# A change to a kernel

A Trainium2 kernel in raw Bass. Each change is traced through the code before it is run; then its result is given, and at the end why.

## The inputs

From the reference program:

~~~python
D_MODEL = 1024
BATCH = 1
SEQ = 256
DEPTH = 2
HEAD_DIM = 64
ATT_HEADS = D_MODEL // HEAD_DIM
ATT_WIDTH = ATT_HEADS * HEAD_DIM
ROT_DIM = HEAD_DIM // 4
ROPE_THETA = 500000.0
DILATED_PATTERNS = ((128, 1), (512, 4), (2048, 16))
MAX_REACH = 2048
Q_BLOCK = 128
SSM_WIDTH = D_MODEL // 2
SSM_GROUP = 16
SSM_GROUPS = SSM_WIDTH // SSM_GROUP
SSM_STATE = 64
POOL_WIDTH = 2 * D_MODEL
POOL_WINDOWS = (2, 4, 8, 16)
POOL_GROUP = POOL_WIDTH // len(POOL_WINDOWS)
EVEN_IN = 4 * ATT_WIDTH + 2 * SSM_WIDTH
EVEN_OUT = ATT_WIDTH + SSM_WIDTH
ODD_IN = 2 * POOL_WIDTH
N_EVEN = (DEPTH + 1) // 2
N_ODD = DEPTH // 2
RMS_EPS = 1e-6
RET_HEAD_DIM = 128
RET_WIDTH = D_MODEL // 2
RET_HEADS = RET_WIDTH // RET_HEAD_DIM
HGRN_HEAD_DIM = 128
HGRN_WIDTH = D_MODEL - RET_WIDTH
HGRN_HEADS = HGRN_WIDTH // HGRN_HEAD_DIM
MIX_WIDTH = RET_WIDTH + HGRN_WIDTH
IN_WIDTHS = [RET_WIDTH] * 4 + [HGRN_WIDTH] * 5
IN_COLS = sum(IN_WIDTHS)
RET_CHUNK = 128
HGRN_CHUNK = 64
ROPE_BASE = 10000.0
def setup_inputs(seed=0):
    out = dict(first_inputs(seed))
    for name, value in second_inputs(seed + 1).items():
        if name != "x":
            out[name + "_2"] = value
    return out
def setup_inputs(seed=0):
    import zlib
    import numpy as np
    out = dict(_drawn_inputs(seed))
    spreads = {}
    factors = {'ssm_a_re': 8.0,
     'ssm_glu_b': 5.917,
     'norm1_g_2': 2.822,
     'ret_norm_g_2': 6.363,
     'hgrn_norm_g_2': 6.573,
     'lower_bounds_2': 8.0,
     'norm2_g_2': 4.292,
     'final_norm_g_2': 2.832}
    for name, (base, spread) in spreads.items():
        noise = np.random.default_rng([zlib.crc32(name.encode()), seed]).standard_normal(out[name].shape)
        drawn = base * np.exp(spread * noise) if base else spread * noise
        out[name] = __import__('jax').numpy.asarray(drawn.astype(out[name].dtype))
    for name, factor in factors.items():
        out[name] = (out[name] * factor).astype(out[name].dtype)
    return out
~~~

## The kernel

This version passes the check below. Parts that the changes do not touch are left out, as marked.

~~~python
from contextlib import ExitStack
import math
import numpy as np
import concourse.bass as bass
from concourse import mybir
F32 = mybir.dt.float32
F32R = mybir.dt.float32r
U8 = mybir.dt.uint8
ALU = mybir.AluOpType
ACT = mybir.ActivationFunctionType
X = mybir.AxisListType.X
P = 128
S = 256
D = 1024
NT = S // P
DC = D // P
HEADS, HD = 16, 64
# ... lines 18 to 21 left out
SB = S // SL
# ... lines 23 to 26 left out
NE, CAP, FF = 16, 32, 1024
# ... lines 28 to 36 left out
VEC = {}
# ... lines 38 to 45 left out
CON = {}
# ... lines 47 to 58 left out
    mult = (d <= 128).astype(float) + ((d % 4 == 0) & (d <= 512)) + ((d % 16 == 0) & (d <= 2048))
# ... lines 60 to 97 left out
class Chain:
    def __init__(self, eng, sem):
        self.eng, self.sem, self.n = eng, sem, 0
    def go(self, ins):
        self.n += 1
        ins.then_inc(self.sem, 1)
    def settle(self):
        self.eng.wait_ge(self.sem, self.n)
    def link(self, ins):
        self.go(ins)
        self.settle()
def build(nc, a, out):
    with ExitStack() as ctx:
        def sb(name, shape, dt=F32):
            return ctx.enter_context(nc.sbuf_tensor(name, shape, dt))
        def sem(name):
            return ctx.enter_context(nc.semaphore(name))
        WORK = 17920
        shared = [("ring", [P, RING, SLOT]), ("xs", [P, NT, D]), ("xT", [P, DC, S]), ("work", [P, WORK])]
        with ExitStack() as names:
            ring, xs, xT, work = [names.enter_context(nc.sbuf_tensor(n, shape, F32)) for n, shape in shared]
        ring_r, xs_r, xT_r, work_r = [sb(n + "_parts", shape, F32R) for n, shape in shared]
        x = sb("x", [P, NT, D])
        row = sb("row", [P, D])
        vec = sb("vec", [P, NVEC])
        con = sb("con", [P, NCON])
        ssq = sb("ssq", [P, NT])
        std = sb("std", [P, NT])
        rstd = sb("rstd", [P, NT])
        DP = [ctx.enter_context(nc.psum_tensor(f"dense{i}", [P, 2, 512], F32)) for i in range(2)]
        WB = [ctx.enter_context(nc.psum_tensor(f"bank{i}", [P, 512], F32)) for i in range(4)]
        def vc(name, c=None):
            lo, hi = VEC[name]
            return vec[:, lo:hi] if c is None else vec[:, lo + c:lo + c + 1]
        def cn(name):
            lo, hi = CON[name]
# ... lines 134 to 170 left out
        eps = sb("eps", [P, 1])
# ... lines 172 to 176 left out
        scale = area(15872, "p (h i n) -> p h i n", h=2, i=NT, n=P)
# ... lines 178 to 202 left out
        x_lo2 = work_r[:, 4096:6144].rearrange("p (c i s) -> p c i s", c=DC, i=NT)
# ... lines 204 to 238 left out
        stat = sb("stat", [P, 8, 8])
# ... lines 240 to 271 left out
        unit_done = sem("unit_done")
# ... lines 273 to 301 left out
        def slot_of(u, parts=None):
            _, k, n = units[u]
            of = lambda mem, t, at=0: mem[:, ring_slot(t), at:at + k * n].rearrange("p (k n) -> p k n", k=k)
# ... lines 305 to 321 left out
        x_in = [sem(f"x_in{i}") for i in range(NT)]
        vec_in = sem("vec_in")
        bmat_in = sem("bmat_in")
        cmat_in = sem("cmat_in")
        pool_in = sem("pool_in")
        row_in = sem("row_in")
        act_own, dve_own, pool_own = sem("act_own"), sem("dve_own"), sem("pool_own")
# ... lines 329 to 335 stand in the diff
        eps_set = sem("eps_set")
        gated = sem("gated")
        pv_done = sem("pv_done")
        rope_done = sem("rope_done")
        frac_ready = sem("frac_ready")
        phi_ready = sem("phi_ready")
        bpow_ready = sem("bpow_ready")
# ... lines 343 to 373 left out
        out_sent = sem("out_sent")
# ... lines 375 to 418 left out
        final_done = sem("final_done")
# ... lines 420 to 424 left out
        def _(sp):
            sp.dma_start(vec[:], a["vectors"]).then_inc(vec_in, 16)
            for i in range(NT):
                sp.dma_start(x[:, i, :], a["x"][0][i * P:(i + 1) * P, :]).then_inc(x_in[i], 16)
            sp.dma_start(con[:], a["constants"]).then_inc(small_in, 16)
            def load(u):
                src, k, n = units[u]
                if free_at(place[u]):
                    sp.wait_ge(unit_done, free_at(place[u]))
                sp.dma_start(slot_of(u), src).then_inc(landed[slot_no[u]], 16)
            for u in range(FIRST2[0]):
                load(u)
            for l in range(2):
# ... lines 438 to 441 left out
                def load_moe(e, j, turn=None):
                    u = MOE[l] + j
                    s = slot_no[u]
                    if turn is not None:
                        sp.wait_ge(unit_done, turn * (6 * TURN_E) + (u - WHEEL + 1))
                    elif j >= WHEEL:
                        sp.wait_ge(unit_done, u - WHEEL + 1)
                    elif s >= RING:
                        sp.wait_ge(gm_sb, 4 * (l + 1))
                    else:
                        sp.wait_ge(unit_done, free_at(place[u]))
# ... lines 453 to 459 left out
                        dst = slot_mem(s).rearrange("p (q n) -> p q n", q=2)
                    sp.dma_start(dst, src).then_inc(landed[s], 16)
                for j in range(6 * TURN_E):
                    load_moe(j // 6, j)
                with sp.Fori(1, NE // TURN_E) as turn:
                    for j in range(6 * TURN_E):
# ... lines 466 to 474 stand in the diff
            g = nc.gpsimd
            gp.wait_ge(x_in[0], 16)
            gp.dma_start(b_rows, a["ssm_b"].rearrange("p (c f n) -> p c f n", c=4, f=2)).then_inc(bmat_in, 16)
            lo, hi = VEC["ssm_d"]
            for i in range(SL):
                gp.dma_start(skip[32 * i:32 * i + 32, :].rearrange("p (j c) -> p j c", j=4),
                             a["vectors"][:, lo:hi].rearrange("(j m) c -> m j c", j=4)).then_inc(skip_in, 16)
            gp.wait_ge(xt_ps, 4)
            gp.dma_start(cmat, a["ssm_c"].rearrange("p (f t m) -> p f t m", f=2, t=SSM_TILES)).then_inc(cmat_in, 16)
            for w, t in enumerate((q_tok, k_tok)):
                gp.wait_ge(dense_out, 3 + 2 * w)
                hv = t.rearrange("p i (h c) -> p i h c", c=HD)
                for i in range(NT):
                    x1, x2 = hv[:, i, :, 0:8], hv[:, i, :, 8:16]
                    cc = cn("rope_c").rearrange("p (i c) -> p i c", i=NT)[:, i:i + 1, :].to_broadcast([P, HEADS, 8])
                    ss = cn("rope_s").rearrange("p (i c) -> p i c", i=NT)[:, i:i + 1, :].to_broadcast([P, HEADS, 8])
# ... lines 491 to 495 left out
                    g.tensor_tensor(x1, t4[0], t4[1], ALU.subtract).then_inc(rope_done, 1)
                    g.tensor_tensor(x2, t4[2], t4[3], ALU.add).then_inc(rope_done, 1)
                    gp.wait_ge(rope_done, 4 * w + 2 * i + 2)
            def high_part(u):
                gp.wait_ge(landed[slot_no[u]], 16 * count_in[u])
                gp.wait_ge(unit_done, free_at(high_place[u]))
                g.tensor_copy(slot_of(u, True)[0], slot_of(u)).then_inc(pool_hi_done, 1)
            gp.wait_ge(ssm_done, 1)
            gp.dma_start(row[:], a["post_norm"][0:1, :].partition_broadcast(P)).then_inc(row_in, 16)
            own.link(g.tensor_copy(gs_hi, gsT))
            g.tensor_tensor(gs_lo, gsT, gs_hi.bitcast(F32), ALU.subtract).then_inc(gs_lo_done, 1)
# ... lines 507 to 510 left out
            gp.wait_ge(x_ready, 2)
            gp.dma_start(row[:], a["post_norm"][1:2, :].partition_broadcast(P)).then_inc(row_in, 16)
            gp.wait_ge(x_ready, 4)
            n_rot = 0
            for l in range(2):
                for w, t in enumerate((rq_tok, rk_tok)):
                    gp.wait_ge(dense_out, 26 + 11 * l + 7 + w)
                    hv = t.rearrange("p i (h c) -> p i h c", c=RD)
                    for i in range(NT):
# ... lines 520 to 527 left out
                        g.tensor_tensor(x1, t4[0], t4[1], ALU.subtract).then_inc(rot_done, 1)
                        g.tensor_tensor(x2, t4[2], t4[3], ALU.add).then_inc(rot_done, 1)
# ... lines 530 to 532 left out
                with gp.Fori(0, NE) as e:
                    gp.wait_ge(csel_sb, e + (NE * l + 1))
                    gp.wait_ge(gt_ps, e + ((NE + 1) * l + 1))
                    for i in range(NT):
                        g.tensor_tensor(wsel[:, i], csel[:, i:i + 1, :].to_broadcast([P, 4, CAP]),
                                        aff[:, i, bass.ds(e, 1)].unsqueeze(2).to_broadcast([P, 4, CAP]),
                                        ALU.mult).then_inc(wsel_sb, 1)
            gp.wait_ge(rot_done, n_rot)
            gp.dma_start(row[:], a["final_norm_g_2"].rearrange("(o n) -> o n", o=1).partition_broadcast(P)).then_inc(row_in, 16)
        @block.scalar
        def _(act):
            own = Chain(act, act_own)
            s = nc.scalar
            def load_sqrt():
                own.link(s.activation(warm[:], eps[:], ACT.Sqrt))
            def rms(i, src):
                own.link(s.activation(xs[:, i, :], src, ACT.Square, accum_out=ssq[:, i:i + 1]))
# ... lines 550 to 563 stand in the diff
            def t_out(u, dst, c0, func=ACT.Copy, d=None):
                act.wait_ge(unit_done, u + 1)
                s.activation(dst[:, c0:c0 + 4, :], DP[u % 2 if d is None else d][:].rearrange("p b (c s) -> p (b c) s", c=2),
                             func).then_inc(dense_out, 1)
            act.wait_ge(vec_in, 16)
            s.activation(small[:, 1, :], vc("log_dt"), ACT.Exp).then_inc(tiny, 1)
            act.wait_ge(tiny, 1)
# ... lines 571 to 573 left out
            for i in range(NT):
                act.wait_ge(x_in[i], 16)
                rms(i, x[:, i, :])
# ... lines 577 to 581 left out
            s.activation(small[:, 8:10, :], small[:, 8:10, :], ACT.Sin, scale=TURN).then_inc(tiny, 1)
# ... lines 583 to 585 left out
            for k in range(2):
                act.wait_ge(bmat_ps, 1)
                s.activation(bmat[:, 8 * k:8 * k + 8].rearrange("p t f m -> p (t f m)"), WB[k][:], ACT.Copy).then_inc(bmat_sb, 1)
            act.wait_ge(xT_ready, 4)
            s.activation(x0_hi, xT[:], ACT.Copy).then_inc(x_hi_done, 1)
            def sincos(c):
                act.wait_ge(frac_ready, 2)
                angle = cs[:, :, 4 * SB * c:4 * SB * (c + 1)]
                s.activation(angle, angle, ACT.Sin, scale=TURN).then_inc(cs_ready, 1)
            def blocks_in(j):
                act.wait_ge(u_ps, 1)
                s.activation(u_blocks.rearrange("p (c j) b -> p j c b", j=4)[:, j],
                             WB[j][:, 0:S].rearrange("p (c b) -> p c b", c=4), ACT.Copy).then_inc(u_sb, 1)
            def bpow_transposed(k):
                act.wait_ge(bt_ps, k + 1)
                both = bass.AP(tensor=cs.tensor, offset=B_AT + 2 * k * P, ap=[[WORK, P], [2048, 2], [P, 2], [1, P]])
                s.activation(both, WB[2 + k % 2][:].rearrange("p (f t n) -> p f t n", f=2, t=2), ACT.Copy).then_inc(bt_sb, 1)
# ... lines 603 to 606 left out
            def tokens_out(i):
                act.wait_ge(yt_ps, 1)
                s.activation(yg.rearrange("p c (b i) -> p i c b", i=SL)[:, i],
                             WB[i][:, 0:S].rearrange("p (c b) -> p c b", c=4), ACT.Copy).then_inc(yg_ready, 1)
            def exps(n):
                for h in (2 * n, 2 * n + 1):
                    act.wait_ge(sc_max, 2 * h + 2)
                    e = esc[:, h % 2]
                    s.activation(e[:, 0:1, :], e[:, 0:1, :], ACT.Exp, scale=-1.0, bias=nmax[:, h, 0:1],
                                 accum_out=esum[:, h, 0:1]).then_inc(sc_exp, 1)
                    s.activation(e[:, 1:3, :], e[:, 1:3, :], ACT.Exp, scale=-1.0, bias=nmax[:, h, 1:2],
                                 accum_out=esum[:, h, 1:2]).then_inc(sc_exp, 1)
            def high_part(u):
                act.wait_ge(landed[slot_no[u]], 16 * count_in[u])
                if high_place[u] > place[u] and free_at(high_place[u]):
                    act.wait_ge(unit_done, free_at(high_place[u]))
                s.activation(slot_of(u, True)[0], slot_of(u), ACT.Copy).then_inc(hi_done, 1)
            act.wait_ge(unit_done, 1)
            s.activation(u_steps, DP[0][:].rearrange("p z (c b i) -> p (z c) i b", c=2, i=SL), ACT.Copy).then_inc(dense_out, 1)
# ... lines 626 to 663 left out
            for c in range(4):
                s.activation(sg[:, c, :], DP[0][:, c // 2, (c % 2) * S:(c % 2 + 1) * S], ACT.Sigmoid,
                             bias=vc("glu_b", c)).then_inc(dense_out, 1)
# ... lines 667 to 698 left out
            s.activation(lbt[:, 2, :], lbt[:, 0, :], ACT.Sigmoid, scale=-1.0).then_inc(lb_sig, 1)
            for l in range(2):
# ... lines 701 to 706 left out
                for d in range(2):
                    high_part(u + 4 + d)
                    act.wait_ge(unit_done, u + d + 3)
                    z = DP[d][:].rearrange("p b (c s) -> p (b c) s", c=2)
                    s.activation(decays[:, 1 - d], z, ACT.Sigmoid).then_inc(dense_out, 1)
                    s.activation(k2[:, d], z, ACT.Sigmoid, scale=-1.0).then_inc(dense_out, 1)
                def mixed_keys(n):
                    half = 1 << (n - 1)
# ... lines 715 to 718 left out
                    s.activation(kmix[n % 2].rearrange("p (m r n) -> p m r n", r=2, n=half),
                                 bass.AP(tensor=q2.tensor, offset=K2_AT, ap=dims), ACT.Copy).then_inc(km_ready, 1)
# ... lines 721 to 734 left out
                for j in range(NT):
                    own.link(s.activation(rtmp[:], WB[2 + j][:], ACT.Square, scale=RD ** -0.5,
                                          accum_out=stat[:, 0, j:j + 1]))
                s.activation(stat[:, 1, 0:2], stat[:, 0, 0:2], ACT.Sqrt, scale=1.0 / 512, bias=eps[:]).then_inc(head_std, 1)
                tok_out(u + 6, rv_tok, 0, d=0)
                for w, t in enumerate((rqT, rkT)):
                    act.wait_ge(rt_ps, 2 * l + w + 1)
                    for b in range(2):
                        s.activation(t[:, 2 * b:2 * b + 2, :], WB[b][:].rearrange("p (c s) -> p c s", c=2),
                                     ACT.Copy).then_inc(rt_sb, 1)
# ... lines 745 to 749 left out
                for j in range(NT):
                    for h in range(RH):
                        own.link(s.activation(rtmp[:, 0:P], WB[2 + j][:, h * P:(h + 1) * P], ACT.Square,
                                              accum_out=stat[:, 2, 4 * j + h:4 * j + h + 1]))
                t_out(u + 8, rgT, 0, ACT.Silu, d=0)
                s.activation(stat[:, 3, :], stat[:, 2, :], ACT.Sqrt, scale=1.0 / RD, bias=eps[:]).then_inc(head_std, 1)
                load_sqrt()
                for i in range(NT):
                    act.wait_ge(x_ready, 5 + 6 * l + i)
# ... lines 759 to 761 left out
                for i in range(NT):
                    s.activation(affe[:, i, :], WB[0][:, NE * i:NE * i + NE], ACT.Exp, scale=rstd[:, i:i + 1],
                                 bias=stat[:, 5, i:i + 1], accum_out=stat[:, 6, i:i + 1]).then_inc(lg_exp, 1)
                with act.Fori(0, NE) as e:
                    act.wait_ge(unit_done, e * 6 + (MOE[l] + 4))
                    s.activation(sgate, WB[0][:, 0:256], ACT.Silu).then_inc(sg_sb, 1)
                    act.wait_ge(gt_ps, e + ((NE + 1) * l + 2))
                    s.activation(wselT, WB[1][:, 256:512].rearrange("p (i s) -> p i s", i=NT), ACT.Copy).then_inc(gt_sb, 1)
                    act.wait_ge(ht_ps, e + (NE * l + 1))
                    s.activation(hidT, WB[2][:, 0:256].rearrange("p (b c) -> p b c", b=2), ACT.Copy).then_inc(ht_sb, 1)
                load_sqrt()
                for i in range(NT):
                    act.wait_ge(x_ready, 6 + 6 * l + 2 * (i + 1))
                    rms(i, x[:, i, :])
        @block.vector
        def _(dve):
            own = Chain(dve, dve_own)
# ... lines 779 to 792 stand in the diff
                    dve.wait_ge(xt_ps, count["xt"])
# ... lines 794 to 816 stand in the diff
                return small[:, n, :]
            dve.wait_ge(vec_in, 16)
            dve.wait_ge(tiny, 2)
            own.link(tt(sm(3), vc("log_dt"), sm(2), ALU.subtract))
            own.link(stt(sm(3), sm(3), 1.0, sm(1), ALU.add, ALU.mult))
            tt(sm(4), vc("a_re"), sm(3), ALU.mult).then_inc(tiny_v, 1)
            own.link(tt(sm(7), vc("a_im"), sm(3), ALU.mult))
            own.link(ts(sm(10), sm(7), 1.0 / (2 * math.pi), None, ALU.mult))
            own.link(ts(sm(11), sm(10), ROUND, None, ALU.add))
            own.link(ts(sm(11), sm(11), -ROUND, None, ALU.add))
            own.link(stt(sm(12), sm(11), -6.28125, sm(7), ALU.mult, ALU.add))
            own.link(stt(sm(12), sm(11), -(2 * math.pi - 6.28125), sm(12), ALU.mult, ALU.add))
            ts(sm(0), sm(12), 1.0 / (2 * math.pi), None, ALU.mult).then_inc(phi_ready, 1)
            dve.wait_ge(phi_ready, 1)
            own.link(ts(sm(8), sm(0), 0.25, None, ALU.add))
            own.go(ts(sm(10), sm(8), ROUND, None, ALU.add))
            own.link(ts(sm(11), sm(0), ROUND, None, ALU.add))
            own.link(ts(small[:, 10:12, :], small[:, 10:12, :], -ROUND, None, ALU.add))
            own.link(tt(sm(8), sm(8), sm(10), ALU.subtract))
            tt(sm(9), sm(0), sm(11), ALU.subtract).then_inc(tiny_v, 1)
# ... lines 837 to 860 left out
            v.memset(stat[:, 7, 0:1], 0.0).then_inc(bpow_ready, 1)
# ... lines 862 to 886 left out
            v.memset(stat[:, 7, 0:1], 0.0).then_inc(cpow_ready, 1)
# ... lines 888 to 896 left out
            tt(cs[:, 1, :], cs[:, 1, :], nearest[1], ALU.subtract).then_inc(frac_ready, 1)
            own.settle()
            tt(cs[:, 0, :], cs[:, 0, :], nearest[0], ALU.subtract).then_inc(frac_ready, 1)
            dve.wait_ge(frac_ready, 2)
            tt(steps, sm(2).unsqueeze(2).to_broadcast([P, SSM_TILES, SB]),
               cn("not_first").unsqueeze(1).to_broadcast([P, SSM_TILES, SB]), ALU.mult).then_inc(dve_own, 1)
# ... lines 903 to 928 left out
            def low_part(u, quarter=None):
# ... lines 930 to 933 left out
                hi, lo = slot_of(u, True)
# ... lines 935 to 1021 left out
            for g, more in enumerate(((24, 25), (), (26,), ())):
# ... lines 1023 to 1026 left out
                for c in range(4):
                    ins = stt(gT[:, 4 * g + c, :], d[:, c // 2, (c % 2) * S:(c % 2 + 1) * S], vc("pscale", 4 * g + c),
# ... lines 1029 to 1037 left out
            for l in range(2):
# ... lines 1039 to 1056 left out
                def pick(n):
                    dve.wait_ge(lv_ps, 9 * l + n + 1)
                    for tl in range(NT):
                        src = WB[2 * (n % 2) + tl][:].rearrange("p (h t) -> p h t", h=RH)
                        if n == 0:
                            ins = v.tensor_copy(pairs[:, tl], src)
                        elif n == LEVELS:
                            ins = v.tensor_copy(cross[:, tl], src)
                        else:
                            m = masks[:, n:n + 1, :].to_broadcast([P, RH, P])
                            ins = v.copy_predicated(pairs[:, tl], m, src)
                        ins.then_inc(lv_sb, 1)
                view = lambda at, dims: bass.AP(tensor=q2.tensor, offset=at, ap=[[WORK, P]] + dims)
                def operands(n):
                    half = 1 << (n - 2)
# ... lines 1072 to 1116 left out
                def merge(k):
                    gain, gate = ((f"ret_{l}", rgT), (f"hgrn_{l}", hgT))[k]
                    for b in range(2):
# ... lines 1120 to 1126 left out
                        tt(m_lo[:, both, :], mT[:, both, :], m_hi[:, both, :].bitcast(F32), ALU.subtract).then_inc(gm_sb, 1)
                dve.wait_ge(dense_out, DO + 10)
# ... lines 1129 to 1132 left out
                for j in range(NT):
                    tt(mix[:, j, 0:512].rearrange("p (h n) -> p h n", h=RH), WB[2 + j][:].rearrange("p (h n) -> p h n", h=RH),
                       stat[:, 3, 4 * j:4 * j + 4].unsqueeze(2).to_broadcast([P, RH, P]), ALU.mult).then_inc(mix_tok, 1)
                dve.wait_ge(dense_out, DO + 11)
                merge(0)
                for i in range(NT):
                    if i == 0:
                        dve.wait_ge(tile0_ps, 3 + l)
                    else:
                        dve.wait_ge(unit_done, MOE[l])
                    tt(x[:, i, :], x[:, i, :], DP[i][:].rearrange("p b n -> p (b n)"), ALU.add).then_inc(x_ready, 1)
# ... lines 1144 to 1149 left out
                stt(stat[:, 5, 0:2], stat[:, 4, 0:2], -1.0, rstd[:], ALU.mult, ALU.mult).then_inc(lg_max, 1)
                dve.wait_ge(lg_exp, 2 * (l + 1))
                own.link(v.reciprocal(stat[:, 6, 2:4], stat[:, 6, 0:2]))
                tt(aff, affe, stat[:, 6, 2:4].unsqueeze(2).to_broadcast([P, NT, NE]), ALU.mult).then_inc(aff_sb, 1)
# ... lines 1154 to 1175 left out
                def expert_out(e):
                    dve.wait_ge(unit_done, e * 6 + (MOE[l] + 6))
                    v.tensor_copy(ye, WB[3][:, 0:256]).then_inc(ye_sb, 1)
                def choose(e, first=False):
                    if not first:
                        dve.wait_ge(wsel_sb, e * 2 + 2 * NE * l)
                    tt(csel, slot[:, :, bass.ds(e, 1)].to_broadcast([P, NT, CAP]),
                       cn("slots").unsqueeze(1).to_broadcast([P, NT, CAP]), ALU.is_equal).then_inc(csel_sb, 1)
# ... lines 1184 to 1196 left out
                expert_out(NE - 2)
                expert_input(NE - 1)
                hidden(NE - 1)
                expert_out(NE - 1)
                dve.wait_ge(sc_y, NE * (l + 1))
                for i in range(NT):
                    for b in range(2):
# ... lines 1204 to 1215 stand in the diff
                stt(xs[:, i, :], x[:, i, :], rstd[:, i:i + 1], row[:], ALU.mult, ALU.mult).then_inc(final_done, 1)
        @block.tensor
        def _(pe):
            mm, tr = nc.tensor.matmul, nc.tensor.transpose
            def arrived(u):
                if u in SPLIT:
# ... lines 1222 to 1232 left out
            def token_unit(u, act_T, d, slots=()):
# ... lines 1234 to 1245 left out
                last.then_inc(unit_done, 1)
            def t_unit(u, act_T, d, slots=()):
# ... lines 1248 to 1261 left out
                last.then_inc(unit_done, 1)
            def rows_unit(u, act_T, first, last_unit, slots=()):
                w = slot_of(u, u in SPLIT)
                arrived(u)
                for i in range(NT):
                    for n in range(2):
                        ahead(slots, 2 * i + n)
                        for k in range(4):
                            if u in SPLIT:
                                last = products(DP[i][:, n, :], [t[k][:, i * P:(i + 1) * P] for t in act_T],
                                                [t[:, k, 512 * n:512 * n + 512] for t in w], first and k == 0,
                                                last_unit and k == 3)
# ... lines 1274 to 1289 stand in the diff
                    last.then_inc(xt_ps, 1)
            def tile_in_xT():
                count["xT"] += 2
                pe.wait_ge(xT_ready, count["xT"])
            pe.wait_ge(small_in, 16)
            for i in range(NT):
                transpose_x(i)
            tile_in_xT()
            tile_in_xT()
# ... lines 1299 to 1306 left out
            def blocks(_):
                pe.wait_ge(dense_out, 1)
# ... lines 1309 to 1352 left out
            def outputs(c):
# ... lines 1354 to 1359 left out
                for t in tiles_of(c):
                    o, at = WB[2 + c % 2][:, SB * (t % 4):SB * (t % 4) + SB], SB * (t % 4)
# ... lines 1362 to 1399 left out
            def turned(n):
# ... lines 1401 to 1409 left out
            def values(n):
                pe.wait_ge(et_sb, 2 * n + 2)
                for i, j, k, start, stop in ((0, 0, 0, True, True), (1, 0, 1, True, False), (1, 1, 2, False, True)):
                    for h in range(2):
                        r, at = slice(64 * h, 64 * h + 64), (2 * n + h) * HD
# ... lines 1415 to 1420 left out
            def at(step, n):
                return lambda: step(n)
# ... lines 1423 to 1425 left out
            for m in range(1, 11):
                if m > 1:
                    pe.wait_ge(dense_out, read_out[m - 2])
# ... lines 1429 to 1442 left out
            pe.wait_ge(dense_out, 14)
# ... lines 1444 to 1452 left out
            def pooled(g):
                pe.wait_ge(dense_out, 16 + g + 1)
# ... lines 1455 to 1465 left out
            for g in range(4):
                if g >= 2:
                    pe.wait_ge(dense_out, 16 + g - 1)
                if g == 1:
                    pe.wait_ge(dense_out, 16)
                token_unit(14 + g, (xT_r, x_lo), DP[g % 2], [[], [at(pooled, g - 1)], [], []] if g else
                           [[], [at(transpose_x, 1)], [tile_in_xT], []])
            for g in range(4):
                pe.wait_ge(dense_out, 16 + 4 + g - 1)
                t_unit(18 + g, (xT_r, x_lo), DP[g % 2], [[], [at(pooled, 3)], [], []] if g == 0 else ())
            for g in range(4):
                if g < 2:
                    pe.wait_ge(dense_out, 16 + 8 - 1 + g)
# ... lines 1479 to 1481 left out
                c = slice(4 * g, 4 * g + 4)
                t_unit(22 + g, (mix_hi[:, c, :], mix_lo[:, c, :].rearrange("p c (i s) -> p c i s", i=NT)), DP[g % 2])
            pe.wait_ge(gated, 12)
            for n in range(4):
                pe.wait_ge(g_lo_done, n + 1)
                rows_unit(26 + n, [[t[:, 4 * n + c, :] for c in range(4)] for t in (g_hi, g_lo)], n == 0, n == 3,
# ... lines 1488 to 1497 stand in the diff
                        pe.wait_ge(km_ready, (LEVELS - 1) * l + n)
                    if n >= 2:
                        pe.wait_ge(lv_sb, 18 * l + 2 * (n - 1))
                    for tl in range(NT):
                        for h in range(RH):
                            o = WB[2 * (n % 2) + tl][:, h * P:(h + 1) * P]
# ... lines 1504 to 1509 left out
                            else:
                                half = 1 << (n - 1)
# ... lines 1512 to 1543 left out
                def ret_out(h):
                    if h == 0:
                        pe.wait_ge(mix_tok, 4 * l + 2)
                        pe.wait_ge(dense_out, DO + 9)
# ... lines 1548 to 1561 left out
                                          mix[:, i, ch * P:(ch + 1) * P], ident)
                        last.then_inc(gm_ps, 1)
                read_out = (1, 2, 4, 6, 7, 8, 9, 10, 11)
                ahead_of = {4: [[], [], [at(level, 0)], [at(level, 1)]],
                            5: [[at(level, 2)], [at(level, 3)], [at(level, 4)], [at(level, 5)]],
                            6: [[at(level, 6)], [at(level, 7)], [at(level, 8)], [hgrn_out]],
# ... lines 1568 to 1577 stand in the diff
                        token_unit(u + n, xs[:].rearrange("p i (c s) -> p c i s", c=DC), DP[n % 2], ahead_of.get(n, ()))
                        continue
                    (token_unit if n in (0, 4, 5, 6) else t_unit)(u + n, (xT_r, x_lo2), DP[n % 2], ahead_of.get(n, ()))
                pe.wait_ge(dense_out, DO + 11)
                for n in range(2):
                    pe.wait_ge(gm_sb, 4 * l + 2 * (n + 1))
                    chunks = range(4 - 4 * n, 8 - 4 * n)
                    rows_unit(OUT2[l] + n, [[t[:, c, :] for c in chunks] for t in (m_hi, m_lo)], n == 0, n == 1,
                              [[], [], [at(mix_transposes, 0)], []] if n == 0 else ())
                pe.wait_ge(router_in, 32)
                for i in range(NT):
                    pe.wait_ge(x_ready, 5 + 6 * l + i)
                    transpose_rows(x, i)
                    tile_in_xT()
                    for k in range(DC):
                        last = mm(WB[0][:, NE * i:NE * i + NE], xT[:, k, i * P:(i + 1) * P], wr[:, l, k, :], start=k == 0,
                                  stop=k == DC - 1)
# ... lines 1595 to 1599 left out
                pe.wait_ge(zero_set, l + 2)
                yb = [DP[r // 2][:, r % 2, :] for r in range(4)]
                for r in range(4):
                    last = mm(yb[r], zeros, xT[:, 0:2, :].rearrange("p c s -> p (c s)"), start=True, stop=True)
                    if r >= 2:
                        last.then_inc((ge_ps, gt_ps)[r - 2], 1)
                pe.wait_ge(slot_sb, l + 1)
# ... lines 1607 to 1613 stand in the diff
                    pe.wait_ge(csel_sb, e + (NE * l + 1))
                    for i in range(NT):
                        for q in range(4):
                            last = mm(WB[3][32 * q:32 * q + 32, 256:512].rearrange("p (b m) -> p b m", b=2), csel[:, i, :],
                                      xs[:, i, :].rearrange("p (m q b) -> p q b m", q=4, b=2)[:, q], start=i == 0,
                                      stop=i == 1, skip_group_check=True)
                    last.then_inc(ge_ps, 1)
# ... lines 1621 to 1625 left out
                def expert(e, j0, turn=None, more=True):
                    one = e + (NE * l + 1)
                    def in_place(j):
                        s = slot_no[MOE[l] + j0 + j]
                        had = 16 * count_in[MOE[l] + j0 + j]
                        pe.wait_ge(landed[s], had if turn is None else turn * (16 * (6 * TURN_E // WHEEL)) + had)
                        return slot_mem(s)
                    pe.wait_ge(xe_sb, one)
                    for j in range(4):
# ... lines 1635 to 1640 left out
                        last.then_inc(unit_done, 1)
# ... lines 1642 to 1654 left out
                    for j in range(2):
                        w = in_place(4 + j)
                        for qq in range(2):
                            for b in range(2):
                                q = 2 * j + qq
                                for r in range(4):
                                    at = qq * 2 * FF + b * FF + 256 * r
# ... lines 1662 to 1664 left out
                        last.then_inc(unit_done, 1)
# ... lines 1666 to 1669 left out
                    for i in range(NT):
                        for r in range(4):
                            rows = slice(32 * r, 32 * r + 32)
# ... lines 1673 to 1726 left out
~~~

## The check

Each version is built for the chip and then run in the instruction-level simulator with its race detector on. The run must end, and the outputs must be finite and agree with the reference within bounds. A version can fail by a data race, a semaphore race, a deadlock, NaN or inf, wrong values, a read of memory that it has not written, or a refusal by the build. The simulator fills memory that was never written with NaN and refuses most reads of bytes that still belong to an earlier tile.

## Change 1, to the kernel above

~~~diff
--- before.py
+++ after.py
@@ -329,7 +329,12 @@
         x_ready = sem("x_ready")
         std_ready = sem("std_ready")
         tile0_ps = sem("tile0_ps")
+        half_ps = sem("half_ps")
         xs_ready = sem("xs_ready")
+        sum_half = sem("sum_half")
+        gain_hi = sem("gain_hi")
+        gained = sem("gained")
+        full_ready = sem("full_ready")
         xt_ps = sem("xt_ps")
         xT_ready = sem("xT_ready")
         dense_out = sem("dense_out")
@@ -466,9 +471,10 @@
                         load_moe(turn * TURN_E + j // 6, j, turn)
                 for j in range(6 * TURN_E * (NE // TURN_E), 6 * NE):
                     load_moe(j // 6, j)
-            sp.wait_ge(final_done, NT)
-            sp.dma_start(out.rearrange("(i p) n -> p i n", p=P), xs[:]).then_inc(out_sent, 16)
-            sp.wait_ge(out_sent, 16)
+            for i in range(NT):
+                sp.wait_ge(final_done, i + 1)
+                sp.dma_start(out[i * P:(i + 1) * P, :], xs[:, i, :]).then_inc(out_sent, 16)
+            sp.wait_ge(out_sent, 16 * NT)
         @block.gpsimd
         def _(gp):
             own = Chain(gp, pool_own)
@@ -550,14 +556,29 @@
                 s.activation(std[:, i:i + 1], ssq[:, i:i + 1], ACT.Sqrt, scale=1.0 / D, bias=eps[:]).then_inc(std_ready, 1)
             def norm_between(last, k):
                 load_sqrt()
-                for i in range(NT):
-                    if i == 0:
-                        act.wait_ge(tile0_ps, k)
-                    else:
-                        act.wait_ge(unit_done, last + 1)
-                    rms(i, DP[i][:].rearrange("p a b -> p (a b)"))
-                    act.wait_ge(x_ready, 2 * (k - 1) + i + 1)
-                    rms(i, x[:, i, :])
+                at = 2 * (k - 1)
+                dense_rms = lambda i: rms_halves(i, DP[i], (half_ps, at + i + 1), (tile0_ps, k) if i == 0 else (unit_done, last + 1))
+                sum_rms = lambda i: rms_halves(i, x[:, i, :].rearrange("p (b n) -> p b n", b=2), (sum_half, at + i + 1),
+                                               (x_ready, at + i + 1))
+                dense_rms(0)
+                sum_rms(0)
+                dense_rms(1)
+                gain_high(0, at)
+                sum_rms(1)
+                gain_high(1, at)
+            def rms_halves(i, of, first, second):
+                act.wait_ge(*first)
+                own.link(s.activation(xs[:, i, 0:512], of[:, 0, :], ACT.Square, accum_out=stat[:, 7, 0:1]))
+                own.go(s.activation(stat[:, 7, 1:2], stat[:, 7, 0:1], ACT.Identity, scale=1.0 / D, bias=eps[:]))
+                act.wait_ge(*second)
+                own.link(s.activation(xs[:, i, 512:1024], of[:, 1, :], ACT.Square, accum_out=ssq[:, i:i + 1]))
+                s.activation(std[:, i:i + 1], ssq[:, i:i + 1], ACT.Sqrt, scale=1.0 / D, bias=stat[:, 7, 1:2]).then_inc(std_ready, 1)
+            def gain_high(i, at):
+                for half in range(2):
+                    c = slice(4 * half, 4 * half + 4)
+                    act.wait_ge(gained, 2 * (at + i) + half + 1)
+                    s.activation(xT_r[:, c, i * P:(i + 1) * P], xs[:].rearrange("p i (c s) -> p c i s", c=DC)[:, c, i, :],
+                                 ACT.Copy).then_inc(gain_hi, 1)
             def tok_out(u, dst, lo, scale=1.0, d=None):
                 act.wait_ge(unit_done, u + 1)
                 s.activation(dst[:, :, lo:lo + 512], DP[u % 2 if d is None else d][:], ACT.Copy, scale=scale).then_inc(dense_out, 1)
@@ -779,14 +800,16 @@
             v = nc.vector
             tt, ts, stt = v.tensor_tensor, v.tensor_scalar, v.scalar_tensor_tensor
             v.memset(eps[:], EPS).then_inc(eps_set, 1)
-            count = {"std": 0, "xt": 0}
+            count = {"std": 0, "xt": 0, "hi": 0}
             def inverse(i):
                 count["std"] += 1
                 dve.wait_ge(std_ready, count["std"])
                 own.link(v.reciprocal(rstd[:, i:i + 1], std[:, i:i + 1]))
             def normalise(i):
                 inverse(i)
-                ts(xs[:, i, :], x[:, i, :], rstd[:, i:i + 1], None, ALU.mult).then_inc(xs_ready, 1)
+                for b in range(2):
+                    half = slice(512 * b, 512 * b + 512)
+                    ts(xs[:, i, half], x[:, i, half], rstd[:, i:i + 1], None, ALU.mult).then_inc(xs_ready, 1)
             def gain_out(i, name, low=None):
                 for half in range(2):
                     count["xt"] += 1
@@ -794,23 +817,32 @@
                     g = vc(name)[:, 4 * half:4 * half + 4].unsqueeze(2).to_broadcast([P, 4, P])
                     if low is not None:
                         c = slice(4 * half, 4 * half + 4)
-                        full = xs[:].rearrange("p i (c s) -> p c i s", c=DC)[:, c, i, :]
-                        hi = xT_r[:, c, i * P:(i + 1) * P]
-                        own.link(tt(full, WB[2 * i + half][:].rearrange("p (c s) -> p c s", c=4), g, ALU.mult))
-                        own.link(v.tensor_copy(hi, full))
-                        tt(low[:, c, i, :], full, hi.bitcast(F32), ALU.subtract).then_inc(xT_ready, 1)
+                        tt(xs[:].rearrange("p i (c s) -> p c i s", c=DC)[:, c, i, :],
+                           WB[2 * i + half][:].rearrange("p (c s) -> p c s", c=4), g, ALU.mult).then_inc(gained, 1)
                         continue
                     tt(xT[:, 4 * half:4 * half + 4, i * P:(i + 1) * P],
                        WB[2 * i + half][:].rearrange("p (c s) -> p c s", c=4), g, ALU.mult).then_inc(xT_ready, 1)
+                for half in range(2 if low is not None else 0):
+                    count["hi"] += 1
+                    dve.wait_ge(gain_hi, count["hi"])
+                    c = slice(4 * half, 4 * half + 4)
+                    tt(low[:, c, i, :], xs[:].rearrange("p i (c s) -> p c i s", c=DC)[:, c, i, :],
+                       xT_r[:, c, i * P:(i + 1) * P].bitcast(F32), ALU.subtract).then_inc(xT_ready, 1)
             def norm_between(k, name):
                 dve.wait_ge(row_in, 16 * k)
                 for i in range(NT):
                     inverse(i)
-                    stt(xs[:, i, :], DP[i][:].rearrange("p b n -> p (b n)"), rstd[:, i:i + 1], row[:], ALU.mult,
-                        ALU.mult).then_inc(dense_out, 1)
-                    dve.wait_ge(dense_out, {1: 14, 2: 24}[k] + i + 1)
-                    tt(x[:, i, :], x[:, i, :], xs[:, i, :], ALU.add).then_inc(x_ready, 1)
+                    for b in range(2):
+                        half = slice(512 * b, 512 * b + 512)
+                        ins = stt(xs[:, i, half], DP[i][:, b, :], rstd[:, i:i + 1], row[:, half], ALU.mult, ALU.mult)
+                        if b:
+                            ins.then_inc(dense_out, 1)
+                            dve.wait_ge(dense_out, {1: 14, 2: 24}[k] + i + 1)
+                        else:
+                            own.link(ins)
+                        tt(x[:, i, half], x[:, i, half], xs[:, i, half], ALU.add).then_inc((sum_half, x_ready)[b], 1)
                     dve.wait_ge(x_ready, 2 * (k - 1) + i + 1)
+                    dve.wait_ge(sum_half, 2 * (k - 1) + i + 1)
                     normalise(i)
                     gain_out(i, name, x_lo if k == 1 else x_lo2)
             def sm(n):
@@ -1204,12 +1236,26 @@
                         tt(x[:, i, 512 * b:512 * b + 512].rearrange("p (r n) -> p r n", r=2),
                            x[:, i, 512 * b:512 * b + 512].rearrange("p (r n) -> p r n", r=2),
                            DP[b][:, :, 256 * i:256 * i + 256], ALU.add).then_inc(x_ready, 1)
-                dve.wait_ge(x_ready, 10 + 6 * l)
                 if l == 0:
+                    rows_of = lambda c, i: xs[:].rearrange("p i (c s) -> p c i s", c=DC)[:, c, i, :]
                     for i in range(NT):
+                        dve.wait_ge(x_ready, 8 + 2 * i)
                         normalise(i)
+                        for half in range(2):
+                            count["xt"] += 1
+                            dve.wait_ge(xt_ps, count["xt"])
+                            c = slice(4 * half, 4 * half + 4)
+                            tt(rows_of(c, i), WB[2 * i + half][:].rearrange("p (c s) -> p c s", c=4),
+                               vc("n1_1")[:, c].unsqueeze(2).to_broadcast([P, 4, P]), ALU.mult).then_inc(full_ready, 1)
+                    dve.wait_ge(full_ready, 4)
                     for i in range(NT):
-                        gain_out(i, "n1_1", x_lo2)
+                        for half in range(2):
+                            c = slice(4 * half, 4 * half + 4)
+                            hi = xT_r[:, c, i * P:(i + 1) * P]
+                            own.link(v.tensor_copy(hi, rows_of(c, i)))
+                            tt(x_lo2[:, c, i, :], rows_of(c, i), hi.bitcast(F32), ALU.subtract).then_inc(xT_ready, 1)
+                else:
+                    dve.wait_ge(x_ready, 16)
             dve.wait_ge(row_in, 48)
             for i in range(NT):
                 inverse(i)
@@ -1274,16 +1320,19 @@
                                 continue
                             last = mm(DP[i][:, n, :], act_T[k][:, i * P:(i + 1) * P], w[:, k, 512 * n:512 * n + 512],
                                       start=first and k == 0, stop=last_unit and k == 3)
+                        if last_unit and n == 0:
+                            last.then_inc(half_ps, 1)
                     if i == 0 and last_unit:
                         last.then_inc(tile0_ps, 1)
                 last.then_inc(unit_done, 1)
-            count = {"xs": 0, "xT": 0}
+            count = {"xs": 0, "xT": 0, "full": 0}
             def transpose_x(i):
-                count["xs"] += 1
-                pe.wait_ge(xs_ready, count["xs"])
                 transpose_rows(xs, i)
             def transpose_rows(rows, i):
                 for half in range(2):
+                    if rows is xs:
+                        count["xs"] += 1
+                        pe.wait_ge(xs_ready, count["xs"])
                     for c in range(4):
                         last = tr(WB[2 * i + half][:, c * P:(c + 1) * P],
                                   rows[:, i, (4 * half + c) * P:(4 * half + c + 1) * P], ident)
@@ -1488,10 +1537,11 @@
                           [[], [], [lambda: pe.wait_ge(gated, 16)], []] if n == 0 else ())
             for l in range(2):
                 u, DO = FIRST2[l], 26 + 11 * l
+                def full_rows():
+                    count["full"] += 2
+                    pe.wait_ge(full_ready, count["full"])
                 transpose_x(0)
-                if l == 1:
-                    transpose_x(1)
-                tile_in_xT()
+                (full_rows if l else tile_in_xT)()
                 def level(n):
                     pe.wait_ge(lv_ready, LV * l + (2 * n + 1 if n >= 2 else 3))
                     if 1 <= n < LEVELS:
@@ -1568,10 +1618,13 @@
                             7: [[at(ret_transposes, 0)], [at(ret_transposes, 1)], [at(ret_scores, 0)], [at(ret_scores, 1)]],
                             8: [[at(ret_out, 0), at(ret_scores, 2)], [at(ret_out, 1), at(ret_scores, 3)],
                                 [at(ret_out, 2)], [at(ret_out, 3), at(mix_transposes, 1)]]}
-                ahead_of[0] = [[], [] if l else [at(transpose_x, 1)], [tile_in_xT], []]
+                ahead_of[0] = [[], [at(transpose_x, 1)], [full_rows if l else tile_in_xT], []]
                 for n in range(9):
                     if n == 1 and l == 0:
                         pe.wait_ge(dense_out, DO)
+                    if n == 1 and l == 1:
+                        tile_in_xT()
+                        tile_in_xT()
                     if n >= 2:
                         pe.wait_ge(dense_out, DO + read_out[n - 2])
                     if u + n in WHOLE:
@@ -1607,7 +1660,7 @@
                 for i in range(NT):
                     last = tr(WB[2][:, NE * i:NE * i + NE], rankT[:, i * P:(i + 1) * P], ident[0:NE, 0:NE])
                 last.then_inc(slot_ps, 1)
-                count["xs"] += NT
+                count["xs"] += 2 * NT
                 def gather(e):
                     if isinstance(e, int) and e == 0:
                         pe.wait_ge(xs_ready, count["xs"])
~~~

### Trace

1. The diff by hunk.
 - Semaphores `half_ps`, `sum_half`, `gain_hi`, `gained`, `full_ready` are added.
 - sp: the output store becomes one DMA per tile.
 - act: `norm_between` squares halves through `rms_halves` (scratch `xs`, `stat[:, 7, 0:2]`, `ssq`), and `gain_high` writes `xT_r`.
 - dve: `normalise` increments `xs_ready` twice; `gain_out` hands the high copy to ScalarE; `norm_between` works by halves.
 - dve, l == 0 tail: per-tile `x_ready` waits, products into `xs` with `full_ready`, then hi and `x_lo2`.
 - pe: `half_ps` in `rows_unit`; `xs_ready` waited per half; `full_rows` replaces `tile_in_xT` for l == 1; gather count `2 * NT`.

2. Output store. `sp.wait_ge(final_done, i + 1)` precedes the DMA of `xs[:, i, :]`, and tile 1's final product writes another slice. Both DMAs share `out_sent`, but the only wait is for the full 32. This closes.

3. `half_ps`. It fires after k = 3 of n = 0 in a last unit: tile 0 gives 1 and tile 1 gives 2 for k = 1, then 3 and 4 for k = 2. ScalarE waits `at + i + 1` with at = 0 or 2, which agrees. The l layers raise it further, unwaited. ScalarE then reads `DP[i][:, 0, :]` while TensorE writes `DP[i][:, 1, :]`. Each is 512 fp32, one 2 KiB bank; the Trainium skill's PSUM page forbids only the same bank and quadrant at once. `n == 1` carries `tile0_ps` or `unit_done`, so no bank is shared.

4. `rms_halves`. The first Square is linked, so Identity reads a finished `stat[:, 7, 0:1]`. Identity goes through `own.go`; the linked second Square settles on the count that includes it, so Sqrt sees both `ssq` and its bias. Value: sqrt(s1/D + s0/D + eps), correct. Could the next Identity overwrite `stat[:, 7, 1:2]` while an earlier Sqrt reads it? From `sum_rms(0)` to `dense_rms(1)` a whole linked Square lies between, queued behind Sqrt, and the skill's TensorE page states ScalarE's queue as strict FIFO. The `stat[:, 7, 0:1]` memsets by dve belong to the much earlier SSM stage, ahead of `frac_ready`, which ScalarE waits on.

5. Scratch against dve. `sum_rms(0)` squares into `xs[:, 0, 0:512]` after `sum_half`, which the dve add raises once it has read that half. The other half waits for `x_ready`. dve's `stt` for b = 0 is linked, and b = 1 raises `dense_out`, so `DP[i]` is released only after both halves are read. `normalise` waits for `x_ready`, `sum_half` and `std_ready`. No overlap remains.
 `dense_rms(1)` writes `xs[:, 1, 0:512]` earlier than before, at `half_ps`. The operands of the last rows units (`g_hi`, `g_lo` for k = 2) are placed in left-out lines; no printed line puts them in `xs`.

6. Cycle check on `norm_between`. ScalarE order: dense 0, sum 0, dense 1, high 0, sum 1, high 1. dve order: inverse 0, add 0, normalise 0, `gain_out(0)` (needs `xt_ps` and `gain_hi` 1, 2), inverse 1, add 1. dense 1 needs only the last unit. TensorE transposes tile 0 after that unit, so `gained` 1, 2 come, then `gain_hi` 1, 2, then add 1 and sum 1. `std_ready` order dense 0, sum 0, dense 1, sum 1 matches the four inverses. `gained` waits are 1, 2 | 3, 4 and 5..8 for k = 2. No cycle.

7. `gain_out`. The product overwrites `xs[:, i, half]` after that half's `xt_ps`. ScalarE reads it after `gained`; dve's subtraction waits for `gain_hi`. ScalarE writing F32R by Copy matches `high_part`. `xT_ready` still rises twice per tile.

8. `xs_ready`. Each `normalise` gives 2, and `transpose_rows` adds 1 per half if `rows is xs`; router transposes of `x` skip it. For the gather, `2 * NT` = 4 fits two `normalise` calls per layer; those calls stand in left-out lines 1144-1175, and the old `NT` fits two such calls.

9. Tail of l = 0. `x_ready` before the MoE additions is 6; tile 0 takes it to 8, tile 1 to 10, so `8 + 2 * i` is right, and layer 1 ends at 16. ScalarE's rms waits are also 8 and 10. Then `full_ready` 1, 2 for tile 0 and 3, 4 for tile 1. TensorE: `transpose_x(0)`, `full_ready` 2, unit 0 with `transpose_x(1)` in slot 1 and `full_ready` 4 in slot 2. dve's wait for tile 1's transposes is met inside unit 0, before slot 2. Unit 1 then waits `xT_ready` twice by 2, as many as dve issues. The total equals the old one.

10. Can unit 0 write `DP[0]` while dve's tile 1 addition still reads it? TensorE knows `full_ready` 2, whereas dve waited only for `x_ready` 8. Both tile 1 additions are issued before `normalise(0)`, though. The linked reciprocal, two `ts` and two products run behind them, and VectorE's queue is strict FIFO, so their reads are over. `DP[1]` is used only after `x_ready` 10.

11. Unit 0 of l = 1 must read `xs`, not `xT_r`, for `full_ready` to suffice. The branch `if u + n in WHOLE` passes `xs[:]`; the set is in left-out lines, and the added waits at n == 1 fit unit 0 being in it. `xs` is not rewritten meanwhile: dve only reads it after `full_ready` 4. `xT_r` and `x_lo2` are written while unit 0 reads neither.

12. Weighing. No count disagrees, no cycle appears, and the operands are legal. The riskiest new access is unit 0's write to `DP[0]` after the relaxed `dve.wait_ge(x_ready, 8 + 2 * i)`; `full_rows` behind the FIFO additions closes it. What remains is the left-out `WHOLE` set and the left-out `normalise` calls. The forecast is a pass.

Verdict before the run: it passes the check (chance of passing: 75 in 100).

### Result

The version passed the check. It also gave the right result on a Trainium2 chip.

## Why change 1 passed

A near version failed with a data race:

~~~text
PsumBankConflict: PSUM bank conflict (core 0): DVE READ(bank0) and the earlier Activation READ(bank0) both use PSUM bank 4, partitions 0-31, and nothing orders them: the earlier instruction is Activation instruction #121 and engine DVE is only synchronized with Activation instructions through #118.
Prior Instruction I-923 : ACT Activation out=[dt.float32r@xT_parts_set+768:[[2048, 128], [1, 128]]] in=[dt.float32@bank0_set+384:[[512, 128], [1, 128]], 0, dt.float32@vec_set+11:[[160, 128], [1, 1]], 0] func=ActivationFunctionType.Identity  update:S[gain_hi]++1
[cut]
~~~

From that version to this one:

~~~diff
--- before.py
+++ after.py
@@ -334,4 +334,5 @@
         sum_half = sem("sum_half")
         gain_hi = sem("gain_hi")
+        gained = sem("gained")
         full_ready = sem("full_ready")
         xt_ps = sem("xt_ps")
@@ -563,7 +564,7 @@
                 sum_rms(0)
                 dense_rms(1)
-                gain_high(0, ("pre1", "n1_0")[k - 1], 4 * k, 8 * at)
+                gain_high(0, at)
                 sum_rms(1)
-                gain_high(1, ("pre1", "n1_0")[k - 1], 4 * k, 8 * at)
+                gain_high(1, at)
             def rms_halves(i, of, first, second):
                 act.wait_ge(*first)
@@ -573,10 +574,10 @@
                 own.link(s.activation(xs[:, i, 512:1024], of[:, 1, :], ACT.Square, accum_out=ssq[:, i:i + 1]))
                 s.activation(std[:, i:i + 1], ssq[:, i:i + 1], ACT.Sqrt, scale=1.0 / D, bias=stat[:, 7, 1:2]).then_inc(std_ready, 1)
-            def gain_high(i, name, turned, done):
-                for c in range(DC):
-                    if c % 4 == 0:
-                        act.wait_ge(xt_ps, turned + 2 * i + c // 4 + 1)
-                    s.activation(xT_r[:, c, i * P:(i + 1) * P], WB[2 * i + c // 4][:, (c % 4) * P:(c % 4 + 1) * P], ACT.Identity,
-                                 scale=vc(name, c)).then_inc(gain_hi, 1)
+            def gain_high(i, at):
+                for half in range(2):
+                    c = slice(4 * half, 4 * half + 4)
+                    act.wait_ge(gained, 2 * (at + i) + half + 1)
+                    s.activation(xT_r[:, c, i * P:(i + 1) * P], xs[:].rearrange("p i (c s) -> p c i s", c=DC)[:, c, i, :],
+                                 ACT.Copy).then_inc(gain_hi, 1)
             def tok_out(u, dst, lo, scale=1.0, d=None):
                 act.wait_ge(unit_done, u + 1)
@@ -816,13 +817,16 @@
                     g = vc(name)[:, 4 * half:4 * half + 4].unsqueeze(2).to_broadcast([P, 4, P])
                     if low is not None:
-                        for c in range(4 * half, 4 * half + 4):
-                            count["hi"] += 1
-                            dve.wait_ge(gain_hi, count["hi"])
-                            ins = stt(low[:, c, i, :], WB[2 * i + half][:, (c % 4) * P:(c % 4 + 1) * P], vc(name, c),
-                                      xT_r[:, c, i * P:(i + 1) * P].bitcast(F32), ALU.mult, ALU.subtract)
-                        ins.then_inc(xT_ready, 1)
+                        c = slice(4 * half, 4 * half + 4)
+                        tt(xs[:].rearrange("p i (c s) -> p c i s", c=DC)[:, c, i, :],
+                           WB[2 * i + half][:].rearrange("p (c s) -> p c s", c=4), g, ALU.mult).then_inc(gained, 1)
                         continue
                     tt(xT[:, 4 * half:4 * half + 4, i * P:(i + 1) * P],
                        WB[2 * i + half][:].rearrange("p (c s) -> p c s", c=4), g, ALU.mult).then_inc(xT_ready, 1)
+                for half in range(2 if low is not None else 0):
+                    count["hi"] += 1
+                    dve.wait_ge(gain_hi, count["hi"])
+                    c = slice(4 * half, 4 * half + 4)
+                    tt(low[:, c, i, :], xs[:].rearrange("p i (c s) -> p c i s", c=DC)[:, c, i, :],
+                       xT_r[:, c, i * P:(i + 1) * P].bitcast(F32), ALU.subtract).then_inc(xT_ready, 1)
             def norm_between(k, name):
                 dve.wait_ge(row_in, 16 * k)
~~~

In `gain_out` with `low`, the bank `WB[2 * i + half]` now has one reader. VectorE waits for `xt_ps`, multiplies the bank into `xs` and raises `gained`. ScalarE's `gain_high` waits for `gained` and reads only that `xs` half in SBUF. `dve.wait_ge(gain_hi, count["hi"])` then guards the subtraction, which reads `xs` and `xT_r`.

The near version had both engines read the bank in 128-column pieces. ScalarE made `xT_r` for each c from `WB[2 * i + c // 4]`, and VectorE's `stt` for c waited only for that c's `gain_hi`. With c = 0 counted, VectorE read `bank0` while ScalarE could still be reading c = 1 to 3 of it.

The message fits: I-923 reads `bank0_set+384` and writes `xT_parts_set+768`, so it is c = 3 of tile 0. It is Activation instruction #121, while DVE is synchronized only through #118. If those numbers count the activations, #118 is c = 0.

The deciding rule is on the skill's PSUM page: two engines may not use one bank and quadrant at once, reads against reads included, even at disjoint columns. The message applies it. The kernel before the change kept those reads on VectorE alone, and its `v.tensor_copy(hi, full)` read `full` in `xs`, not the bank. The near version on a chip: not run.

The trace in hindsight. The forecast was right. Step 7 decided it: the product goes to `xs`, ScalarE reads that after `gained`, and the subtraction waits for `gain_hi`. It did not add that this leaves each WB bank a single reader during `gain_out`, which is what the near version lacked; step 12 ranked unit 0's write to `DP[0]` as riskiest instead.

The recount agrees: `gained` 1 to 8, `half_ps` 1 to 4, and `x_ready` 8 and 10 in layer 0, ending at 16.

Steps 5, 8 and 11 rested on left-out lines: where `g_hi` and `g_lo` lie, the two `normalise` calls per layer, and `WHOLE`. The pass in the simulator and the right result on the chip settle these doubts for the runs made.

To carry over. When work on a PSUM tile is split between ScalarE and VectorE, check whether both read the same bank and whether a wait covers every read the other engine makes of it, not just the piece being used. Passing the value on through SBUF leaves the bank one reader.
